# A change to a kernel

A Trainium2 kernel in Tile. Each change is traced through the code before it is run; then its result is given, and at the end why.

## The inputs

From the reference program:

~~~python
D_MODEL = 1024
BATCH = 1
SEQ = 1024
DEPTH = 1
N_MIXERS = 3
EPS = 1e-6
ATTN_GROUPS = ((128, 1), (512, 4), (2048, 16))
ATTN_N_GROUPS = len(ATTN_GROUPS)
ATTN_HEADS_PER_GROUP = 8
ATTN_HEAD_DIM = 64
ATTN_BLOCK = 128
ATTN_GROUP_WIDTH = ATTN_HEADS_PER_GROUP * ATTN_HEAD_DIM
ATTN_IN_WIDTH = ATTN_N_GROUPS * 3 * ATTN_GROUP_WIDTH
CONV_CHANNELS = D_MODEL
CONV_WIDTH = 31
HGRN_EXPAND = 128
HGRN_HEADS = D_MODEL // HGRN_EXPAND
HGRN_KEY_DIM = HGRN_HEADS * HGRN_EXPAND
HGRN_HEAD_V = D_MODEL // HGRN_HEADS
HGRN_VALUE_DIM = HGRN_HEADS * HGRN_HEAD_V
HGRN_CHUNK = 64
FFN_HIDDEN = 2816
FFN_CONV_WIDTH = 3
N_ATTN_LAYERS = len(range(0, DEPTH, N_MIXERS))
N_CONV_LAYERS = len(range(1, DEPTH, N_MIXERS))
N_HGRN_LAYERS = len(range(2, DEPTH, N_MIXERS))
kernel_name = "hybrid_dilated_attn_conformer_hgrn2_trunk"
_drawn_inputs = setup_inputs
def setup_inputs(seed: int = 0) -> dict:
    key = jax.random.key(seed)
    ks = iter(jax.random.split(key, 32))
    D = D_MODEL
    F2 = 2 * FFN_HIDDEN
    def nrm(shape, scale):
        return scale * jax.random.normal(next(ks), shape, jnp.float32)
    def gain(shape):
        return 1.0 + nrm(shape, 0.02)
    return {
        "x": nrm((BATCH, SEQ, D), 1.0),
        "mixer_norm": gain((DEPTH, D)),
        "ffn_norm": gain((DEPTH, D)),
        "attn_w_in": nrm((N_ATTN_LAYERS, D, ATTN_IN_WIDTH), D ** -0.5),
        "attn_q_gain": gain((N_ATTN_LAYERS, ATTN_N_GROUPS, ATTN_HEAD_DIM)),
        "attn_k_gain": gain((N_ATTN_LAYERS, ATTN_N_GROUPS, ATTN_HEAD_DIM)),
        "attn_w_out": nrm((N_ATTN_LAYERS, ATTN_GROUP_WIDTH, D), ATTN_GROUP_WIDTH ** -0.5),
        "conv_w_in": nrm((N_CONV_LAYERS, D, 2 * CONV_CHANNELS), D ** -0.5),
        "conv_b_in": nrm((N_CONV_LAYERS, 2 * CONV_CHANNELS), 0.02),
        "conv_dw_w": nrm((N_CONV_LAYERS, CONV_WIDTH, CONV_CHANNELS), CONV_WIDTH ** -0.5),
        "conv_dw_b": nrm((N_CONV_LAYERS, CONV_CHANNELS), 0.02),
        "conv_ln_g": gain((N_CONV_LAYERS, CONV_CHANNELS)),
        "conv_ln_b": nrm((N_CONV_LAYERS, CONV_CHANNELS), 0.02),
        "conv_w_out": nrm((N_CONV_LAYERS, CONV_CHANNELS, D), CONV_CHANNELS ** -0.5),
        "conv_b_out": nrm((N_CONV_LAYERS, D), 0.02),
        "hgrn_w_in": nrm((N_HGRN_LAYERS, D, 2 * HGRN_KEY_DIM + 2 * HGRN_VALUE_DIM), D ** -0.5),
        "hgrn_lb_logits": nrm((DEPTH, HGRN_KEY_DIM), 1.0),
        "hgrn_norm_g": gain((N_HGRN_LAYERS, HGRN_VALUE_DIM)),
        "hgrn_w_out": nrm((N_HGRN_LAYERS, HGRN_VALUE_DIM, D), HGRN_VALUE_DIM ** -0.5),
        "ffn_w_up": nrm((DEPTH, D, F2), D ** -0.5),
        "ffn_conv_w": nrm((DEPTH, FFN_CONV_WIDTH, F2), FFN_CONV_WIDTH ** -0.5),
        "ffn_conv_b": nrm((DEPTH, F2), 0.02),
        "ffn_w_down": nrm((DEPTH, FFN_HIDDEN, D), FFN_HIDDEN ** -0.5),
    }
def setup_inputs(seed=0):
    import zlib
    import numpy as np
    out = dict(_drawn_inputs(seed))
    spreads = {}
    factors = {'mixer_norm': 8.0,
     'ffn_norm': 3.78,
     'attn_q_gain': 8.0,
     'attn_k_gain': 8.0,
     'ffn_conv_b': 3.773}
    for name, (base, spread) in spreads.items():
        noise = np.random.default_rng([zlib.crc32(name.encode()), seed]).standard_normal(out[name].shape)
        drawn = base * np.exp(spread * noise) if base else spread * noise
        out[name] = __import__('jax').numpy.asarray(drawn.astype(out[name].dtype))
    for name, factor in factors.items():
        out[name] = (out[name] * factor).astype(out[name].dtype)
    return out
~~~

## The kernel

This version passes the check below. Parts that the changes do not touch are left out, as marked.

~~~python
from contextlib import ExitStack
import concourse.bass as bass
import concourse.tile as tile
from concourse import mybir
from concourse.masks import make_identity
from concourse._compat import with_exitstack
F32 = mybir.dt.float32
F32R = mybir.dt.float32r
I32 = mybir.dt.int32
AF = mybir.ActivationFunctionType
ALU = mybir.AluOpType
AX = mybir.AxisListType
PSUM = bass.MemoryType.PSUM
DRAM = bass.MemoryType.DRAM
P = 128
S = 1024
D = 1024
KT = D // P
NH = 8
DH = 64
GW = NH * DH
F = 2816
NF = F // P
EPS = 1e-6
NEG = -1e30
WA = 11
WB = 10
LA = 2
T = dict(v=2.6, vs=0.85, w=3.1, norm=-0.2, val=0.6, kept=3.2, scale=2.5, hT=4.2, hs=4.45, sc=6.45,
         sm=6.5, w0=8.3, ws0=9.35, w1=10.0, ws1=11.95, mw=10.0, a0=12.2, a1=13.3, mo=12.2,
         fin=14.4, t0=4, so0=1.2, so1=1.4, so2=3.2, so3=3.3, to0=-2.2, to=-3.6, n2=3.0, n2s=5.8,
         xf=-9.8, xs=-5.0, xt=-3.5, wp=1, bd=0.5, bh=0)
@with_exitstack
def trunk(ctx: ExitStack, tc: tile.TileContext, x, mixer_norm, ffn_norm, w_in, q_gain, k_gain,
# ... lines 35 to 42 stand in the diff
    half = const.tile([P, 8], F32, name="half")
    nc.gpsimd.memset(half, -0.5)
    mask = const.tile([P, 2, 2, P], F32, name="mask")
    qpos = const.tile([P, 2], F32, name="qpos")
    mask2 = const.tile([P, P], F32, name="mask2")
    cw = const.tile([P, 4, 2 * NF], F32, name="cw")
    par = cw.rearrange("p k f -> p (k f)")[:, :P].bitcast(I32)
    nc.gpsimd.iota(par, pattern=[[1, P]], base=0, channel_multiplier=1)
    nc.vector.tensor_scalar(par, par, 1, None, op0=ALU.bitwise_and)
    nc.vector.tensor_scalar(mask2, par, NEG, None, op0=ALU.mult)
    nc.gpsimd.affine_select(out=mask2, in_=mask2, compare_op=ALU.is_ge, fill=NEG, base=0,
                            pattern=[[-1, P]], channel_multiplier=1)
    gains = const.tile([P, 6], F32, name="gains")
    dram = ctx.enter_context(tc.tile_pool(name="dram", bufs=1, space=DRAM))
    ud = {(g, hf): dram.tile([S, 264], F32, name=f"ud{g}{hf}") for g in range(3) for hf in range(2)}
    od = dram.tile([S, GW], F32, name="od")
    small = ctx.enter_context(tc.tile_pool(name="small", bufs=4))
    def rstd(ss, n, count):
        t = small.tile([P, 8], F32, name="ms")
        r = small.tile([P, 8], F32, name="rs")
        nc.gpsimd.tensor_scalar(t[:, :n], ss, 1.0 / count, EPS, op0=ALU.mult, op1=ALU.add)
        nc.gpsimd.tensor_tensor(r[:, :n], t[:, :n], half[:, :n], op=ALU.pow)
# ... lines 65 to 70 stand in the diff
    PQ = pq.__enter__()
    ppa = tc.tile_pool(name="ppa", bufs=1, space=PSUM, side="right", reuse_waits="tile")
    PA = ppa.__enter__()
    class Normed:
        def __init__(self, i, xt):
            self.i, self.xt = i, xt
            self.n = A.tile([P, D], F32, name="xn", tag="sm", bufs=2)
            ss = small.tile([P, 1], F32, name="ss1")
            nc.scalar.activation(self.n, xt, AF.Square, accum_out=ss)
            self.r = rstd(ss, 1, D)
        def scale(self):
            nc.vector.scalar_tensor_tensor(self.n, self.xt, self.r, gbc, op0=ALU.mult, op1=ALU.mult)
        def turn(self, q):
            pt = PA.tile([P, 4, P], F32, name="xT", tag="s", bufs=2)
            for j in range(4):
                kt = 4 * q + j
                nc.tensor.transpose(pt[:, j], self.n[:, kt * P:(kt + 1) * P], ident)
            dst = (slice(None), slice(4 * q, 4 * q + 4), slice(self.i * P, (self.i + 1) * P))
            nc.scalar.copy(hh[dst], pt)
            nc.vector.tensor_sub(hl[dst], pt, hh[dst].bitcast(F32))
    slot0 = {2: 0, 1: 8, 0: 7}
    def toks(g, t, k, c):
        return t[:, (k + slot0[g]) % (KT + 1), c * P:(c + 1) * P]
    def reorder(g, k):
        for t, copy in ((hh, nc.scalar.copy if k % 2 else nc.vector.tensor_copy), (hl, nc.gpsimd.tensor_copy)):
            src, dst = (t[:, (k + slot0[x]) % (KT + 1)] for x in (g + 1, g))
            if g == 1:
                src = src.rearrange("p (e r b n) -> p e r b n", e=2, r=4, b=2)
                dst = dst.rearrange("p (r b e n) -> p e r b n", e=2, r=4, b=2)
                for e in range(2):
                    copy(dst[:, e], src[:, e])
            else:
                src = src.rearrange("p (r b e c n) -> p b c e r n", r=4, b=2, e=2, c=4)
                dst = dst.rearrange("p (b c e r n) -> p b c e r n", r=4, b=2, e=2, c=4)
                for b in range(2):
                    for e in range(2):
                        copy(dst[:, b, :, e], src[:, b, :, e])
    def rows(g, t, c):
        t = t.rearrange("(n r) c -> r n c", r=8)
        if g == 0:
            return t[:, c * 16:(c + 1) * 16]
        if g == 1:
            r, b = divmod(c, 2)
            return t[r::4, b * 64:(b + 1) * 64]
        return t[c]
    units = [(2, 0), (2, 1), (1, 0), (1, 1), (0, 0), (0, 1)]
    last = {4: 0, 5: 1}
    Ws = {}
    def load_x(i):
        xt = A.tile([P, D], F32, name="xt", tag="wraw", bufs=4)
        nc.sync.dma_start(xt, rows(2, x, i))
        return xt
    raws = {}
    def load_raw(u, kt):
        g, hf = units[u]
        if u == 0 and kt in (3, 4):
            raw = A.tile([P, D], F32, name="raw0", tag="wraw", bufs=4)[:, :768]
            raw = raw.rearrange("p (t c) -> p t c", t=3)
        else:
            raw = AW.tile([P, 3, 256], F32, name="raw", bufs=3)
        src = w_in[kt * P:(kt + 1) * P, g * 3 * GW:(g + 1) * 3 * GW]
        nc.sync.dma_start(raw, src.rearrange("p (t c) -> p t c", t=3)[:, :, hf * 256:(hf + 1) * 256])
        raws[u, kt] = raw
    def load_w(u, kt):
        w = AW.tile([P, 2, 768], F32R, name="w", bufs=WA)
        rv = raws[u, kt].rearrange("p t c -> p (t c)")
        nc.scalar.copy(w[:, 0], rv)
        (nc.vector if kt in (0, 2, 4, 5, 7) else nc.gpsimd).tensor_sub(w[:, 1], rv, w[:, 0].bitcast(F32))
        Ws[u, kt] = w
    class Block:
        def __init__(self, u, n):
            self.u = u
            self.g, self.hf = units[u]
            self.c = n
            self.has_prev = n > 0 if self.g == 0 else self.g == 1 and n % 2 == 1
            self.prev = None
            self.pT, self.pt = {}, {}
        def project(self, k):
            if k == 0:
                self.qk = PQ.tile([P, 512], F32, name="qk", bufs=2)
            a, b = toks(self.g, hh, k, self.c), toks(self.g, hl, k, self.c)
# ... lines 152 to 154 left out
            nc.tensor.matmul(self.qk, b, w[:, 0, :512], start=False, stop=k == KT - 1)
        def project_v(self, k):
            if k == 0:
                self.vp = PA.tile([P, 256], F32, name="vp", bufs=1)
            a, b = toks(self.g, hh, k, self.c), toks(self.g, hl, k, self.c)
# ... lines 160 to 162 left out
            nc.tensor.matmul(self.vp, b, w[:, 0, 512:], start=False, stop=k == KT - 1)
        def norm(self):
            self.qn = A.tile([P, 8, DH], F32, name="qn", bufs=2)
            nc.scalar.activation(self.qn.rearrange("p h d -> p (h d)"), self.qk, AF.Square)
            ss = small.tile([P, 8], F32, name="ss8")
            nc.vector.tensor_reduce(ss, self.qn, axis=AX.X, op=ALU.add)
            self.r = rstd(ss, 8, DH)
        def scale(self):
            nc.vector.tensor_tensor(self.qn, self.qk.rearrange("p (h d) -> p h d", d=DH),
                                    self.r[:, :, None].to_broadcast([P, 8, DH]), op=ALU.mult)
        def values(self):
            self.v = v = A.tile([P, 4, 2, DH], F32R, name="v", bufs=4)
            vv = self.vp.rearrange("p (h d) -> p h d", h=4)
            nc.scalar.copy(v[:, :, 0], vv)
            nc.vector.tensor_sub(v[:, :, 1], vv, v[:, :, 0].bitcast(F32))
        def own(self, z, e):
            hd = slice(e * DH, (e + 1) * DH)
# ... lines 180 to 182 left out
        def kept(self):
            self.kT = kT = A.tile([P, 2, 2, 2 * P], F32R, name="kT", bufs=2)
            for e in range(2):
                hd = slice(e * DH, (e + 1) * DH)
                for z in range(2):
# ... lines 188 to 190 left out
                    elif self.prev.has_prev:
# ... lines 192 to 195 left out
        def heads_T(self):
            self.tr = PA.tile([P, 4, P], F32, name="tr", tag="tr", bufs=2)
            for j in range(4):
                nc.tensor.transpose(self.tr[:, j], self.qn[:, 2 * j:2 * j + 2], ident)
        def heads_split(self):
            g, tr = self.g, self.tr
            self.qT = qT = A.tile([P, 2, 2, P], F32R, name="qT", bufs=2)
            kT = self.kT
            gq, gk = gains[:, g:g + 1], gains[:, 3 + g:4 + g]
            if self.has_prev:
                parts = [(slice(0, P), kT[:, 0, :, P:], kT[:, 1, :, P:])]
            else:
                parts = [(slice(e * DH, (e + 1) * DH), self.own(0, e), self.own(1, e)) for e in range(2)]
            nc.scalar.activation(qT[:, 0], tr[:, 0:2], AF.Copy, scale=gq)
            for hd, high, _ in parts:
                nc.scalar.activation(high, tr[hd, 2:4], AF.Copy, scale=gk[hd])
            nc.vector.scalar_tensor_tensor(qT[:, 1], tr[:, 0:2], gq, qT[:, 0].bitcast(F32),
                                           op0=ALU.mult, op1=ALU.subtract)
            for hd, high, low in parts:
                nc.vector.scalar_tensor_tensor(low, tr[hd, 2:4], gk[hd], high.bitcast(F32),
                                               op0=ALU.mult, op1=ALU.subtract)
        def scores(self):
            self.lo = lo = 0 if self.has_prev else P
            self.nk = 2 if self.has_prev else 1
            sc = [PA.tile([P, 2, 2 * P], F32, name=f"s{e}", tag="s", bufs=2) for e in range(2)]
            for p in range(2):
                for n, (zq, zk) in enumerate(((0, 0), (0, 1), (1, 0))):
# ... lines 223 to 226 left out
                    for e in range(2):
                        hd = slice(e * DH, (e + 1) * DH)
                        nc.tensor.matmul(sc[e][:, p], self.qT[hd, zq, p], self.kT[hd, zk, p],
                                         start=f, stop=l)
            if self.has_prev:
                src = [sc[h % 2][:, h // 2] for h in range(4)]
            else:
                src = [sc[h // 2][:, 0, h % 2 * P:(h % 2 + 1) * P] for h in range(4)]
            self.src = src
        def softmax(self):
            g, hf, c, lo, src = self.g, self.hf, self.c, self.lo, self.src
            if self.u not in last:
                st = A.tile([P, 264], F32, name="ust", bufs=2)
            else:
                self.mt = A.tile([P, 3, 264], F32, name="mt", bufs=2)
                for z, gg in enumerate([gg for gg in range(3) if gg != g]):
                    nc.sync.dma_start(self.mt[:, z], rows(g, ud[gg, hf], c))
                st = self.mt[:, 2]
            self.st = st
            self.sm = sm = A.tile([P, 4, 2 * P], F32, name="sm", tag="sm", bufs=2)
            m = mask[:, g].rearrange("p a b -> p (a b)")[:, lo:] if g < 2 else mask2
            for h in range(4):
                nc.vector.tensor_tensor_reduce(
                    out=sm[:, h, lo:], in0=src[h], in1=m, op0=ALU.add, op1=ALU.min,
                    scale=-1.0, scalar=3e38, accum_out=st[:, 256 + h:257 + h])
                nc.scalar.activation(sm[:, h, lo:], sm[:, h, lo:], AF.Exp, scale=-1.0,
                                     bias=st[:, 256 + h:257 + h], accum_out=st[:, 260 + h:261 + h])
        def weights_T(self, p):
            lo, nk = self.lo, self.nk
            self.pt[p] = pt = PA.tile([P, 2, nk, P], F32, name="pt", tag="tr", bufs=2)
            for e in range(2):
                for j in range(nk):
                    nc.tensor.transpose(pt[:, e, j], self.sm[:, 2 * p + e, lo + j * P:lo + (j + 1) * P],
                                        ident)
        def weights_split(self, p):
            nk, pt = self.nk, self.pt[p]
            self.pT[p] = pT = A.tile([P, 2, 2, nk, P], F32R, name="pT", tag="pt", bufs=2)
            nc.scalar.copy(pT[:, 0], pt)
            nc.vector.tensor_sub(pT[:, 1], pt, pT[:, 0].bitcast(F32))
        def attend(self, p):
            nk, pT = self.nk, self.pT[p]
            vs = (self.prev.v, self.v) if self.has_prev else (self.v,)
            if p == 0:
                self.uo = PA.tile([P, 4, 2, DH], F32, name="u", bufs=1)
# ... lines 271 to 278 left out
        def finish(self):
            g, hf, c, st, uo = self.g, self.hf, self.c, self.st, self.uo
            nc.vector.tensor_reduce(st[:, 0:256].rearrange("p (h d) -> p h d", h=4),
                                    uo.rearrange("p h z d -> p h d z"), axis=AX.X, op=ALU.add)
            if self.u in last:
                self.merge()
            else:
                nc.sync.dma_start(rows(g, ud[g, hf], c), st)
        def merge_weights(self):
            if self.u not in last:
                return
            mt = self.mt
            nm = small.tile([P, 4], F32, name="nm")
            neg, sums = mt[:, :, 256:260], mt[:, :, 260:264]
            nc.vector.tensor_reduce(nm, neg.rearrange("p g h -> p h g"), axis=AX.X, op=ALU.min)
            e = small.tile([P, 3, 4], F32, name="e")
            nc.vector.tensor_tensor(e, nm[:, None, :].to_broadcast([P, 3, 4]), neg, op=ALU.subtract)
            nc.scalar.activation(e, e, AF.Exp)
            z3 = small.tile([P, 3, 4], F32, name="z3")
            nc.gpsimd.tensor_tensor(z3, e, sums, op=ALU.mult)
            z = small.tile([P, 4], F32, name="z")
            nc.gpsimd.tensor_add(z, z3[:, 0], z3[:, 1])
            nc.gpsimd.tensor_add(z, z, z3[:, 2])
            self.e, self.z = e, z
        def merge_others(self):
            if self.u not in last:
                return
            mt = self.mt
            rz = small.tile([P, 4], F32, name="rz")
            nc.vector.reciprocal(rz, self.z)
            self.f = f = small.tile([P, 3, 4], F32, name="f")
            nc.gpsimd.tensor_tensor(f, self.e, rz[:, None, :].to_broadcast([P, 3, 4]), op=ALU.mult)
            self.o3 = o3 = [mt[:, gg, 0:256].rearrange("p (h d) -> p h d", h=4) for gg in range(2)]
            for gg in range(2):
                nc.gpsimd.tensor_tensor(o3[gg], o3[gg], f[:, gg, :, None].to_broadcast([P, 4, DH]),
                                        op=ALU.mult)
            nc.gpsimd.tensor_add(o3[0], o3[0], o3[1])
        def merge(self):
            hf = self.hf
            o = A.tile([P, 4, DH], F32, name="o", bufs=2)
# ... lines 319 to 327 stand in the diff
    xs = {}
    def get_x(i):
        xs[i] = load_x(i)
    def get_gain():
        nc.sync.dma_start(gbc, mixer_norm.to_broadcast([P, D]))
    def first(i):
        xs[i] = Normed(i, xs[i])
    def tp_gains():
        grow = A.tile([P, 4, P], F32, name="grow", tag="qn", bufs=2)[:6, 0]
        for t in range(2):
            nc.sync.dma_start(grow[0:3, t * DH:(t + 1) * DH], q_gain)
            nc.sync.dma_start(grow[3:6, t * DH:(t + 1) * DH], k_gain)
        tp = PA.tile([P, 512], F32, name="tp", tag="tr", bufs=2)
        nc.tensor.transpose(tp[:, :6], grow, ident[:6, :6])
        nc.vector.tensor_scalar(gains[:, 0:3], tp[:, 0:3], DH ** -0.5, None, op0=ALU.mult)
        nc.vector.tensor_copy(gains[:, 3:6], tp[:, 3:6])
    def make_masks():
        places = A.tile([P, 8, P], F32, name="kpos", tag="wraw", bufs=4)
# ... lines 346 to 349 left out
        kp = PA.tile([P, 4, P], F32, name="kp", tag="tr", bufs=2)
        for g in range(2):
            nc.tensor.transpose(kp[:, g], kpos[:, g], ident)
        nc.vector.tensor_copy(qpos, kp[:, 0:2, 0])
        for g in range(2):
            for j, beyond in enumerate((ALU.is_lt, ALU.is_gt)):
                nc.vector.tensor_scalar(mask[:, g, j], kpos[:, g], qpos[:, g:g + 1], NEG, op0=beyond,
                                        op1=ALU.mult)
    blocks = [Block(u, n) for u in range(6) for n in range(8)]
    early = [(-20, -19.6, -19.35, -18), (-19.1, -17.8, -17.65, .5)]
    for i in range(8):
        t = early[i] if i < 2 else (8 * i - 12, 8 * i + T["xf"], 8 * i + T["xs"], 8 * i + T["xt"])
        at(t[0], get_x, i)
        at(t[1], first, i)
        at(t[2], lambda i: xs[i].scale(), i)
        at(t[3], lambda i: xs[i].turn(0), i)
        at(t[3] + .1, lambda i: xs[i].turn(1), i)
    at(-19.4, get_gain)
    at(2.5, tp_gains)
    at(90, make_masks)
    for g, i in ((1, 16), (0, 32)):
        for k in range(KT):
            at(8 * (i - 1) + T["vs"] * (k - 1) + T["v"] + .02, reorder, g, k)
    SP = WA - KT
    for u in range(6):
        wt = {}
        for kt in range(KT):
            if u == 0:
                t = lead = (-19.5, -19.3, -19.2)[kt] if kt < 3 else -18 + .1 * kt
            elif kt < SP:
                t = 64 * u - 32 + T["wp"] + 4 * kt
                lead = t - 3
            else:
                t = 64 * u - KT + max((kt - SP) * T["vs"] + T["v"] + .01, kt - SP + T["w"])
                lead = max(t - 8, 64 * u - KT + (kt - SP - 3) * 1. + T["w"] + .5) if kt < SP + 3 else wt[kt - 3] + .3
            wt[kt] = t
            at(lead, load_raw, u, kt)
            at(t, load_w, u, kt)
    for i, b in enumerate(blocks):
        b.prev = blocks[i - 1] if b.has_prev else None
        for k in range(KT):
            at(8 * i + k, b.project, k)
            at(8 * i + T["vs"] * k + T["v"], b.project_v, k)
        e = 8 * i + 8
        for name, (step, *args) in dict(
                norm=(b.norm,), val=(b.values,), kept=(b.kept,), scale=(b.scale,), hT=(b.heads_T,),
                hs=(b.heads_split,), sc=(b.scores,), sm=(b.softmax,), w0=(b.weights_T, 0),
                ws0=(b.weights_split, 0), w1=(b.weights_T, 1), ws1=(b.weights_split, 1),
                mw=(b.merge_weights,), a0=(b.attend, 0), a1=(b.attend, 1), mo=(b.merge_others,),
# ... lines 399 to 619 stand in the diff
_SQUEEZE = {"x", "attn_w_in", "attn_q_gain", "attn_k_gain", "attn_w_out", "ffn_w_up", "ffn_conv_w",
            "ffn_w_down"}
def kernel(**inputs):
    import numpy as np
    import concourse.bacc as bacc
    from concourse.bass_utils import run_bass_kernel_spmd
    nc = bacc.Bacc("TRN2", target_bir_lowering=False, num_devices=1, dynamic_dma_scratch_size=1024)
    arrays, args = {}, []
    for name in _INS:
        a = np.asarray(inputs[name])
        if name in _SQUEEZE:
            a = a.reshape(a.shape[1:])
        a = np.ascontiguousarray(a)
        arrays[f"in_{name}"] = a
        args.append(nc.dram_tensor(f"in_{name}", a.shape, mybir.dt.from_np(a.dtype),
                                   kind="ExternalInput").ap())
    o = nc.dram_tensor("out", (S, D), F32, kind="ExternalOutput").ap()
    with tile.TileContext(nc) as tc:
        trunk(tc, *args, o)
    r = run_bass_kernel_spmd(nc, [arrays], core_ids=[0])
    return r.results[0]["out"].reshape(1, S, D)
~~~

## The check

Each version is built for the chip and then run in the instruction-level simulator with its race detector on. The run must end, and the outputs must be finite and agree with the reference within bounds. A version can fail by a data race, a semaphore race, a deadlock, NaN or inf, wrong values, a read of memory that it has not written, or a refusal by the build. The simulator fills memory that was never written with NaN and refuses most reads of bytes that still belong to an earlier tile. Tile gives a tile its slot at its first write; tiles of one tag take their slots in the order in which the code first writes them, while other ready work may be reordered; a deadlock over slots is found when the kernel is built. The race detector takes semaphore waits and drains, with what follows from them, as order. Queue order serves between TensorE's matmuls and transposes, except in the row-tile case below; on another engine it does not order a compute instruction's write after an earlier compute instruction's read, whatever the distance. It also counts as data races, when nothing orders them, two engines on one PSUM bank and 32-partition quadrant, reads included; two matmuls from different row tiles of one tiling mode into one bank and quadrant; and two Pool instructions in which different Q7 cores both read or both write the same 16 partitions, the cores being counted from each operand's start partition. A wait on an engine's compute instruction covers its earlier compute instructions. Most reads of SBUF or PSUM bytes last written under another tensor's name are refused, padding included.

## Change 1, to the kernel above

~~~diff
--- before.py
+++ after.py
@@ -35,8 +35,6 @@
           w_out, w_up, conv_w, conv_b, w_down, out):
     nc = tc.nc
     const = ctx.enter_context(tc.tile_pool(name="const", bufs=1))
-    hh = const.tile([P, KT + 1, S], F32R, name="hh")
-    hl = const.tile([P, KT + 1, S], F32R, name="hl")
     ident = const.tile([P, P], F32, name="ident")
     make_identity(nc, ident)
     gbc = const.tile([P, D], F32, name="gbc")
@@ -65,6 +63,8 @@
         return r[:, :n]
     pw = tc.tile_pool(name="pw", bufs=1, side="left", reuse_waits="tile")
     AW = pw.__enter__()
+    hh = AW.tile([P, KT + 1, S], F32R, name="hh")
+    hl = AW.tile([P, KT + 1, S], F32R, name="hl")
     pa = tc.tile_pool(name="pa", bufs=1, side="right", reuse_waits="tile")
     A = pa.__enter__()
     pq = tc.tile_pool(name="pq", bufs=1, space=PSUM, side="left", reuse_waits="tile")
@@ -319,9 +319,8 @@
             nc.vector.tensor_tensor(o, self.st[:, 0:256].rearrange("p (h d) -> p h d", h=4),
                                     self.f[:, 2, :, None].to_broadcast([P, 4, DH]), op=ALU.mult)
             nc.gpsimd.tensor_add(o, o, self.o3[0])
-            self.o = o.rearrange("p h d -> p (h d)")
-            if self is not blocks[-1]:
-                nc.sync.dma_start(rows(self.g, od, self.c)[..., hf * 256:(hf + 1) * 256], self.o)
+            nc.sync.dma_start(rows(self.g, od, self.c)[..., hf * 256:(hf + 1) * 256],
+                              o.rearrange("p h d -> p (h d)"))
     plan = []
     def at(t, f, *args):
         plan.append((t, len(plan), f, args))
@@ -399,221 +398,363 @@
                 fin=(b.finish,)).items():
             late = not b.has_prev and (T["bd"] if name in ("sc", "sm") else T["bh"] if name in ("hT", "hs") else 0)
             at(e + T[name] + late, step, *args)
-    Bs = {}
-    wo = {}
     N = 8 * len(blocks)
+    xd = dram.tile([S, D], F32, name="xd")
+    gd = dram.tile([F, S], F32, name="gd")
+    class M:
+        wo, ol, oT, x1, n2, h = {}, {}, {}, {}, {}, {}
+    def wide(name):
+        return M.B.tile([P, D], F32, name=name, tag="wide", bufs=11)
+    def ring(name, shape):
+        return M.B.tile(shape, F32R, name=name, tag="ring", bufs=12)
     def load_wo(kt):
-        wo[kt] = A.tile([P, D], F32, name="wraw", tag="wraw", bufs=4)
-        nc.sync.dma_start(wo[kt], w_out[kt * P:(kt + 1) * P, :])
+        M.wo[kt] = A.tile([P, D], F32, name="wraw", tag="wraw", bufs=4)
+        nc.sync.dma_start(M.wo[kt], w_out[kt * P:(kt + 1) * P, :])
     def second_phase():
         nonlocal pw
         pw.__exit__(None, None, None)
         pw = tc.tile_pool(name="pb", bufs=1, side="left", reuse_waits="tile")
-        Bs["B"] = B = pw.__enter__()
-        Bs["x1"] = [None] * 8
+        M.B = pw.__enter__()
         nc.sync.dma_start(gbc, ffn_norm.to_broadcast([P, D]))
-    def split_wo(kt):
-        wo[kt] = split(wo[kt], nc.gpsimd if kt == 1 else nc.vector)
-    def split(raw, eng):
-        B = Bs["B"]
-        h = B.tile(list(raw.shape), F32R, name="wh", tag="w", bufs=WB)
-        l = B.tile(list(raw.shape), F32R, name="wl", tag="w", bufs=WB)
+    def split(raw, name, eng):
+        h, l = (ring(name + z, list(raw.shape)) for z in "hl")
         nc.scalar.copy(h, raw)
         eng.tensor_sub(l, raw, h.bitcast(F32))
         return h, l
+    def split_wo(kt):
+        M.wo[kt] = split(M.wo[kt], "wo", nc.gpsimd if kt == 1 else nc.vector)
     def load_x1(i):
-        Bs["x1"][i] = Bs["B"].tile([P, D], F32, name=f"x1_{i}", tag="x1", bufs=8)
-        tc.keep_in_program_order(nc.sync.dma_start(Bs["x1"][i], x[i * P:(i + 1) * P, :]))
-    ols, oTs, n2 = {}, {}, {}
+        M.x1[i] = wide("x1")
+        nc.sync.dma_start(M.x1[i], x[i * P:(i + 1) * P, :])
     def load_o(i):
-        ol = A.tile([P, GW], F32, name="ol", tag="qn", bufs=2)
-        if i < 7:
-            nc.sync.dma_start(ol, od[i * P:(i + 1) * P])
+        if i < 2:
+            ol = A.tile([P, GW], F32, name="ol", tag="qn", bufs=2)
         else:
-            nc.sync.dma_start(ol[:, :256], rows(0, od, i)[..., :256])
-        ols[i] = ol
+            ol = wide("ol")[:, :GW]
+        nc.sync.dma_start(ol, od[i * P:(i + 1) * P, :])
+        M.ol[i] = ol
     def turn_o(i):
         tr = PA.tile([P, 4, P], F32, name="otr", tag="tr", bufs=2)
         for j in range(4):
-            src = blocks[-1].o[:, (j - 2) * P:(j - 1) * P] if i == 7 and j > 1 else ols[i][:, j * P:(j + 1) * P]
-            nc.tensor.transpose(tr[:, j], src, ident)
-        oTs[i] = oT = A.tile([P, 2, 4, P], F32R, name="oT", tag="wraw", bufs=4)
-        h, l = oT[:, 0], oT[:, 1]
-        if i == 7:
-            tr = tr.rearrange("p j (r n) -> p j n r", r=8)
-            h, l = (t.rearrange("p j (n r) -> p j n r", r=8) for t in (h, l))
-        nc.scalar.copy(h, tr)
-        nc.vector.tensor_sub(l, tr, h.bitcast(F32))
+            nc.tensor.transpose(tr[:, j], M.ol[i][:, j * P:(j + 1) * P], ident)
+        M.oT[i] = oT = ring("oT", [P, 2, 4, P])
+        nc.scalar.copy(oT[:, 0], tr)
+        nc.vector.tensor_sub(oT[:, 1], tr, oT[:, 0].bitcast(F32))
     def out_project(i, hf):
         y = PQ.tile([P, 512], F32, name="y", tag="qk", bufs=2)
-        oT = oTs[i]
+        oT = M.oT[i]
         cs = slice(hf * 512, (hf + 1) * 512)
         for kt in range(4):
-            wh, wl = wo[kt]
+            wh, wl = M.wo[kt]
             nc.tensor.matmul(y, oT[:, 0, kt], wh[:, cs], start=kt == 0, stop=False)
             nc.tensor.matmul(y, oT[:, 0, kt], wl[:, cs], start=False, stop=False)
             nc.tensor.matmul(y, oT[:, 1, kt], wh[:, cs], start=False, stop=kt == 3)
-        x1 = Bs["x1"][i]
+        x1 = M.x1[i]
         nc.vector.tensor_add(x1[:, cs], x1[:, cs], y)
+    def norm2(i):
+        M.n2[i] = n = wide("xn")
+        ss = small.tile([P, 1], F32, name="ss1")
+        nc.scalar.activation(n, M.x1[i], AF.Square, accum_out=ss)
+        r = rstd(ss, 1, D)
+        nc.vector.scalar_tensor_tensor(n, M.x1[i], r, gbc, op0=ALU.mult, op1=ALU.mult)
+        nc.sync.dma_start(xd[i * P:(i + 1) * P, :], M.x1[i])
+    def turn2(i, q):
+        if q == 0:
+            M.h[i] = wide("h").rearrange("p (k t) -> p k t", t=P)
+        pt = PA.tile([P, 4, P], F32, name="xT", tag="s", bufs=2)
+        for j in range(4):
+            kt = 4 * q + j
+            nc.tensor.transpose(pt[:, j], M.n2[i][:, kt * P:(kt + 1) * P], ident)
+        nc.scalar.copy(M.h[i][:, 4 * q:4 * q + 4], pt)
+    def make_b1():
+        M.b1 = [M.B.tile([P, 2, 4, 512], F32R, name=f"b1{z}", bufs=1) for z in range(2)]
+    def make_bt():
+        ppe = tc.tile_pool(name="pe", bufs=1, side="right", reuse_waits="tile")
+        M.pe = ppe
+        M.E = ppe.__enter__()
+        M.bt = [M.E.tile([P, 5, 4, 512], F32R, name=f"bt{z}", bufs=1) for z in range(2)]
+    def put(dst, src, eng):
+        nc.scalar.copy(dst[0], src)
+        eng.tensor_sub(dst[1], src, dst[0].bitcast(F32))
+    def even(i):
+        c = slice(i // 2 * P, (i // 2 + 1) * P)
+        put([b[:, :, :, c] for b in M.b1], M.h[i].rearrange("p (a k) t -> p a k t", a=2), nc.gpsimd)
+    def odd(i, step):
+        c = slice(i // 2 * P, (i // 2 + 1) * P)
+        e, o = M.h[i - 1], M.h[i]
+        e0, e1, o0, o1 = e[:, :4], e[:, 4:], o[:, :4], o[:, 4:]
+        if step == 0:
+            put([b[:, 4, :, c] for b in M.bt], o1, nc.vector)
+            nc.vector.tensor_sub(e0, o0, e0)
+            nc.vector.tensor_sub(o0, o1, o0)
+            nc.vector.tensor_sub(o1, o1, e0)
+            nc.vector.tensor_sub(e1, e1, o1)
+        elif step == 1:
+            put([b[:, 0:2, :, c] for b in M.bt], e.rearrange("p (a k) t -> p a k t", a=2), nc.gpsimd)
+        else:
+            put([b[:, 2:4, :, c] for b in M.bt], o.rearrange("p (a k) t -> p a k t", a=2), nc.vector)
+    def conv_consts(step):
+        if step == 0:
+            M.crow = wide("crow").rearrange("p (k j) -> p k j", j=P)[:, :4]
+            nc.sync.dma_start(M.crow[:2 * NF, 0:3], conv_w.rearrange("k (j p) -> j k p", p=P))
+            nc.sync.dma_start(M.crow[:2 * NF, 3], conv_b.rearrange("o (j p) -> (o j) p", p=P))
+            return
+        cp = PA.tile([P, 4, 2 * NF], F32, name="cp", tag="tr", bufs=2)
+        for k in range(4):
+            nc.tensor.transpose(cp[:, k], M.crow[:2 * NF, k], ident[:2 * NF, :2 * NF])
+        nc.vector.tensor_copy(cw, cp)
+    class Pair:
+        def __init__(self, n):
+            self.n = n
+            self.acc = {}
+        def load(self):
+            self.raw = []
+            for j in (self.n, self.n + NF):
+                r = wide("uraw").rearrange("p (k f) -> p k f", f=P)
+                nc.sync.dma_start(r, w_up[:, j * P:(j + 1) * P].rearrange("(k p) f -> p k f", p=P))
+                self.raw.append(r)
+        def first(self):
+            self.X = split(self.raw[0], "wx", nc.gpsimd)
+        def sums(self, step):
+            g, r = self.raw
+            if step == 0:
+                self.sy = s = wide("sy").rearrange("p (k f) -> p k f", f=P)
+                nc.vector.tensor_add(s[:, :4], r[:, :4], r[:, 4:])
+                nc.vector.tensor_sub(s[:, 4:], s[:, :4], g[:, :4])
+            else:
+                self.sz = s = wide("sz").rearrange("p (k f) -> p k f", f=P)
+                nc.vector.tensor_sub(s[:, :4], g[:, 4:], self.sy[:, 4:])
+                nc.vector.tensor_sub(s[:, 4:], g[:, :4], r[:, :4])
+        def second(self):
+            self.Y = split(self.sy, "wy", nc.gpsimd)
+        def third(self):
+            self.Z = split(self.sz, "wz", nc.gpsimd)
+        def fourth(self):
+            v = ring("wv", [P, 2, 4, P])
+            put([v[:, 0], v[:, 1]], self.raw[1][:, 4:], nc.gpsimd)
+            self.V = v[:, 0], v[:, 1]
+        def product(self, p):
+            W, s, (b, j), bank, begin = {
+                1: ("X", 0, ("b1", 0), "a", True), 2: ("X", 4, ("b1", 1), "b", True),
+                5: ("Y", 0, ("bt", 0), "c", True), 6: ("Y", 4, ("bt", 3), "a", False),
+                3: ("Z", 0, ("bt", 4), "c", False), 7: ("Z", 4, ("bt", 2), "a", False),
+                4: ("V", 0, ("bt", 1), "a", False)}[p]
+            if begin:
+                pool, tag, bufs = (M.PL, "b", 2) if bank == "b" or self.n == 0 and bank == "a" else (M.PR, bank, 3)
+                self.acc[bank] = pool.tile([P, 512], F32, name="u" + bank, tag=tag, bufs=bufs)
+            acc, w, a = self.acc[bank], getattr(self, W), getattr(M, b)
+            for k in range(4):
+                for n, (z, y) in enumerate(((0, 0), (0, 1), (1, 0))):
+                    nc.tensor.matmul(acc, w[z][:, s + k], a[y][:, j, k], start=begin and k == 0 and n == 0,
+                                     stop=k == 3 and n == 2, skip_group_check=True)
+            self.evict(p)
+        def part(self, name):
+            return M.E.tile([P, 512], F32, name=name, tag="part", bufs=4)
+        def evict(self, p):
+            acc = self.acc
+            if p == 1:
+                self.p1 = self.part("p1")
+                nc.scalar.copy(self.p1, acc["a"])
+            elif p == 2:
+                u = wide("ug")
+                self.ug, self.g4 = u, u.rearrange("p (j e t) -> p e j t", e=2, t=P)
+                nc.vector.tensor_add(self.g4[:, 0], self.four(self.p1), self.four(acc["b"]))
+            elif p == 5:
+                self.p5 = self.part("p5")
+                nc.scalar.copy(self.p5, acc["c"])
+            elif p == 6:
+                self.u2 = self.part("u2")
+                nc.scalar.copy(self.u2, acc["a"])
+            elif p == 3:
+                nc.vector.tensor_add(self.g4[:, 1], self.four(self.u2), self.four(acc["c"]))
+            elif p == 7:
+                u = wide("uu")
+                self.uu, self.u4 = u, u.rearrange("p (j e t) -> p e j t", e=2, t=P)
+                nc.vector.tensor_add(self.u4[:, 1], self.four(self.p5), self.four(acc["a"]))
+            else:
+                nc.scalar.copy(self.u4[:, 0], self.four(acc["a"]))
+        @staticmethod
+        def four(t):
+            return t.rearrange("p (j t) -> p j t", t=P)
+        def conv(self, up):
+            u, j = (self.uu, self.n + NF) if up else (self.ug, self.n)
+            c = wide("c")
+            nc.scalar.activation(c, u, AF.Identity, scale=cw[:, 2, j:j + 1], bias=cw[:, 3, j:j + 1])
+            for k in (1, 2):
+                nc.vector.scalar_tensor_tensor(c[:, k:], u[:, :S - k], cw[:, 2 - k, j:j + 1], c[:, k:],
+                                               op0=ALU.mult, op1=ALU.add)
+            if up:
+                self.cu = c
+            else:
+                self.cg = c
+        def silu(self):
+            nc.scalar.activation(self.cg, self.cg, AF.Silu)
+        def gate(self):
+            nc.vector.tensor_mul(self.cu, self.cg, self.cu)
+            nc.sync.dma_start(gd[self.n * P:(self.n + 1) * P, :], self.cu)
+    pairs = [Pair(n) for n in range(NF)]
     at(N + 1.05, second_phase)
+    at(N + 1.06, make_b1)
     for kt in range(4):
         at(N - 12, load_wo, kt)
         at(N + T[f"so{kt}"], split_wo, kt)
     for i in range(8):
         t = N + T["t0"] + 6 * i
-        at(t - 8, load_o, i)
+        at(t - 8 if i < 2 else t - 7, load_o, i)
         at(t - 0.3, load_x1, i)
         at(t + T["to"] if i else t + T["to0"], turn_o, i)
         at(t, out_project, i, 0)
         at(t + 3, out_project, i, 1)
-        at(t + T["n2"], lambda i: n2.update({i: Normed(i, Bs["x1"][i])}), i)
-        at(t + T["n2s"], lambda i: n2[i].scale(), i)
-        at(t + (9.2 if i < 6 else 12.1 if i == 6 else 8), lambda i: n2[i].turn(0), i)
-        at(t + (9.3 if i < 6 else 12.2 if i == 6 else 8.1), lambda i: n2[i].turn(1), i)
-    C = 2
-    NC = NF // C
-    tasks = []
-    for c in range(NC):
-        a, b = c * C, c * C + 1
-        if c < NC - 1:
-            tasks += [("up", a)] + [("down", c - 1, i) for i in range(8) if c] + \
-                [("up", NF + a), ("up", b), ("up", NF + b)]
+        at(t + 5.8, norm2, i)
+        for q in range(2):
+            at(t + 9.2 + .1 * q, turn2, i, q)
+        if i % 2 == 0:
+            at(t + 9.4, even, i)
         else:
-            tasks += [("up", a), ("up", NF + a)] + [("down", c - 1, i) for i in range(4)] + \
-                [("up", b), ("up", NF + b)] + [("down", c - 1, i) for i in range(4, 8)] + \
-                [("down", c, i) for i in range(8)]
-    need = []
-    for t in tasks:
-        if t[0] == "up":
-            need.append(t)
-        elif t[2] == 0:
-            need += [("wd", t[1] * C), ("wd", t[1] * C + 1)]
-    have = {}
-    nxt = [0]
-    def fetch(upto, pool, tag, bufs):
-        while nxt[0] <= min(upto, len(need) - 1):
-            k, j = need[nxt[0]]
-            nxt[0] += 1
-            if k == "up":
-                src = w_up[:, j * P:(j + 1) * P].rearrange("(k p) f -> p k f", p=P)
-                raw = pool.tile([P, KT, P], F32, name="uraw", tag=tag, bufs=bufs)
-            else:
-                src = w_down[j * P:(j + 1) * P, :]
-                raw = pool.tile([P, D], F32, name="draw", tag=tag, bufs=bufs)
-            nc.sync.dma_start(raw, src)
-            have[k, j] = split(raw, nc.gpsimd)
-    gates, G = {}, {}
-    us = {}
-    def up_part(ft, t, kts):
-        if ft not in us:
-            odd = len(us) % 2
-            us[ft] = (F.PB if odd else F.PU).tile([P, 2, 512], F32, name=f"u{odd}", tag="up", bufs=1)
-        (wh, wl), u = have["up", ft], us[ft]
-        for kt in kts:
-            for n, (w, a) in enumerate(((wh, hh), (wh, hl), (wl, hh))):
-                nc.tensor.matmul(u[:, t], w[:, kt], a[:, kt, t * 512:(t + 1) * 512],
-                                 start=kt == 0 and n == 0, stop=kt == KT - 1 and n == 2)
-    def up(ft):
-        fetch(need.index(("up", ft)) + LA, F.E, "raw", 3)
-        for t in range(2):
-            up_part(ft, t, range(KT))
-        return activate(ft)
-    def activate(ft):
-        E, u = F.E, us[ft]
-        u = u.rearrange("p a b -> p (a b)")
-        c = E.tile([P, S], F32, name="c", tag="t", bufs=4)
-        nc.scalar.activation(c, u, AF.Identity, scale=cw[:, 2, ft:ft + 1], bias=cw[:, 3, ft:ft + 1])
-        for k in (1, 2):
-            nc.vector.scalar_tensor_tensor(c[:, k:], u[:, :S - k], cw[:, 2 - k, ft:ft + 1], c[:, k:],
-                                           op0=ALU.mult, op1=ALU.add)
-        if ft < NF:
-            nc.scalar.activation(c, c, AF.Silu)
-            gates[ft] = c
-            return []
-        j = ft - NF
-        def gate():
-            nc.vector.tensor_mul(c, gates[j], c)
-            gh = E.tile([P, S], F32R, name="gh", tag="g", bufs=8)
-            gl = E.tile([P, S], F32R, name="gl", tag="g", bufs=8)
-            G[j] = gh, gl
-            nc.scalar.copy(gh, c)
-        def low():
-            gh, gl = G[j]
-            nc.vector.tensor_sub(gl, c, gh.bitcast(F32))
-        return [gate, low]
-    def down(c, i):
-        if i == 0:
-            fetch(need.index(("wd", c * C + 1)) + LA, F.E, "raw", 3)
-        ts = slice(i * P, (i + 1) * P)
-        y = F.PB.tile([P, 2, 512], F32, name="y", tag="dn", bufs=2)
-        for hf in range(2):
-            for n in range(C):
-                j = c * C + n
-                (gh, gl), (wh, wl) = G[j], have["wd", j]
-                cs = slice(hf * 512, (hf + 1) * 512)
-                nc.tensor.matmul(y[:, hf], gh[:, ts], wh[:, cs], start=n == 0, stop=False)
-                nc.tensor.matmul(y[:, hf], gh[:, ts], wl[:, cs], start=False, stop=False)
-                nc.tensor.matmul(y[:, hf], gl[:, ts], wh[:, cs], start=False, stop=n == C - 1)
-        x1 = Bs["x1"]
-        if c < NC - 1:
-            nc.vector.tensor_add(x1[i], x1[i], y.rearrange("p a b -> p (a b)"))
-            return
-        for hf in range(2):
-            cs = slice(hf * 512, (hf + 1) * 512)
-            nc.vector.tensor_add(x1[i][:, cs], x1[i][:, cs], y[:, hf])
-            if i == 7:
-                nc.sync.dma_start(out[ts, cs], x1[i][:, cs])
-        if i < 7:
-            nc.sync.dma_start(out[ts, :], x1[i])
-    class F:
-        pass
-    def conv_consts(step):
-        if step == 0:
-            F.crow = A.tile([P, 4, P], F32, name="crow", tag="qn", bufs=2)
-            nc.sync.dma_start(F.crow[:2 * NF, 0:3], conv_w.rearrange("k (j p) -> j k p", p=P))
-            nc.sync.dma_start(F.crow[:2 * NF, 3], conv_b.rearrange("o (j p) -> (o j) p", p=P))
-            return
-        cp = PA.tile([P, 4, 2 * NF], F32, name="cp", tag="tr", bufs=2)
-        for k in range(4):
-            nc.tensor.transpose(cp[:, k], F.crow[:2 * NF, k], ident[:2 * NF, :2 * NF])
-        nc.vector.tensor_copy(cw, cp)
-    def enter_ffn():
+            for s in range(3):
+                at(max(t + 9.5, N + 16) + .5 * s, odd, i, s)
+    t = N + T["t0"] + 42
+    at(N + 15, lambda: pa.__exit__(None, None, None))
+    at(N + 15.1, make_bt)
+    at(t - 20, conv_consts, 0)
+    at(t - 12, conv_consts, 1)
+    at(t - 10, pairs[0].load)
+    at(t + 3.5, pairs[0].first)
+    at(t + 2, pairs[1].load)
+    def left_banks():
         pq.__exit__(None, None, None)
-        F.pu = tc.tile_pool(name="pu", bufs=1, space=PSUM, side="left", reuse_waits="tile")
-        F.PU = F.pu.__enter__()
-        up_part(0, 0, range(KT - 2))
-    t = N + T["t0"] + 42
-    at(N + T["t0"] + 21, fetch, 0, A, "wraw", 4)
-    at(t - 7.9, conv_consts, 0)
-    at(t + 3.1, fetch, 1, A, "wraw", 4)
-    at(t + 6.3, conv_consts, 1)
-    at(t + 6, enter_ffn)
+        M.pl = tc.tile_pool(name="pl", bufs=1, space=PSUM, side="left", reuse_waits="tile")
+        M.PL = M.pl.__enter__()
+    at(t + 6, left_banks)
+    at(t + 6.1, pairs[0].product, 1)
+    at(t + 6.2, pairs[0].product, 2)
     ET = mybir.EngineType
     ctx.enter_context(tc.manual_schedule(engines={ET.PE, ET.Activation, ET.DVE, ET.Pool}))
     for _, _, f, args in sorted(plan, key=lambda x: x[:2]):
         f(*args)
     ppa.__exit__(None, None, None)
-    pa.__exit__(None, None, None)
-    F.pe = tc.tile_pool(name="pe", bufs=1, side="right", reuse_waits="tile")
-    F.E = F.pe.__enter__()
-    F.pb = tc.tile_pool(name="ppb", bufs=1, space=PSUM, side="right", reuse_waits="tile")
-    F.PB = F.pb.__enter__()
-    fetch(LA, F.E, "raw", 3)
-    up_part(0, 0, range(KT - 2, KT))
-    up_part(0, 1, range(KT))
-    activate(0)
-    later = []
-    for t, after in zip(tasks[1:], tasks[2:] + [None]):
-        if t[0] == "down":
-            down(*t[1:])
-        else:
-            later += up(t[1])
-        if later and (t[0] == "down" or after[0] == "up"):
-            later.pop(0)()
-            if after[0] == "up":
-                while later:
-                    later.pop(0)()
-    for p in (F.pb, F.pu, F.pe, pw):
+    M.pr = tc.tile_pool(name="pr", bufs=1, space=PSUM, side="right", reuse_waits="tile")
+    M.PR = M.pr.__enter__()
+    p0, p1 = pairs[:2]
+    p1.first()
+    p0.sums(0)
+    p0.sums(1)
+    p0.second()
+    p1.product(1)
+    p0.third()
+    p1.product(2)
+    p0.fourth()
+    p1.sums(0)
+    p0.product(5)
+    p1.sums(1)
+    p0.product(6)
+    pairs[2].load()
+    p1.second()
+    p0.product(3)
+    p0.conv(False)
+    p1.third()
+    p0.product(7)
+    p0.silu()
+    p1.product(5)
+    p1.fourth()
+    p0.product(4)
+    p0.conv(True)
+    p1.product(6)
+    p0.gate()
+    pairs[2].first()
+    p1.product(3)
+    pairs[2].sums(0)
+    p1.product(7)
+    pairs[2].sums(1)
+    p1.conv(False)
+    for n in range(2, NF + 1):
+        old, p, new = pairs[n - 1], *((pairs + [None] * 3)[n:n + 2])
+        if p:
+            p.product(1)
+            p.second()
+        if new:
+            new.load()
+        old.silu()
+        old.product(4)
+        old.conv(True)
+        if p is None:
+            old.gate()
+            break
+        p.product(2)
+        p.third()
+        if new:
+            pass
+        p.product(5)
+        old.gate()
+        p.fourth()
+        p.product(6)
+        if new:
+            new.first()
+        p.product(3)
+        if new:
+            new.sums(0)
+        p.product(7)
+        p.conv(False)
+        if new:
+            new.sums(1)
+    raws = {}
+    def load_down(m):
+        h, f = divmod(m, NF)
+        w, g = wide("draw"), wide("graw")[:, :512]
+        nc.sync.dma_start(w, w_down[f * P:(f + 1) * P, :])
+        nc.sync.dma_start(g, gd[f * P:(f + 1) * P, h * 512:(h + 1) * 512])
+        raws[m] = w, g
+    ready = {}
+    def split_down(m):
+        w, g = raws.pop(m)
+        gs = ring("g", [P, 2, 512])
+        put([gs[:, 0], gs[:, 1]], g, nc.vector)
+        ready[m] = gs, split(w, "wd", nc.gpsimd)
+    def down(acc, m, i, first, last):
+        gs, (wh, wl) = ready[m]
+        ts = slice(i * P, (i + 1) * P)
+        for o in range(2):
+            y, cs = acc[i, o], slice(o * 512, (o + 1) * 512)
+            nc.tensor.matmul(y, gs[:, 0, ts], wh[:, cs], start=first, stop=False)
+            nc.tensor.matmul(y, gs[:, 0, ts], wl[:, cs], start=False, stop=False)
+            nc.tensor.matmul(y, gs[:, 1, ts], wh[:, cs], start=False, stop=last)
+    AHEAD, TAIL = 3, 3
+    for m in range(AHEAD):
+        load_down(m)
+    for m in range(AHEAD - 1):
+        split_down(m)
+    for h in range(2):
+        acc = {}
+        for n, (i, o) in enumerate([(i, o) for i in range(4) for o in range(2)]):
+            pool, tag, bufs = (M.PL, "b", 2) if n < 2 else (M.PR, "ac"[n % 2], 3)
+            acc[i, o] = pool.tile([P, 512], F32, name="y", tag=tag, bufs=bufs)
+        for f in range(NF):
+            m = h * NF + f
+            if m + AHEAD < 2 * NF:
+                load_down(m + AHEAD)
+            if m + AHEAD - 1 < 2 * NF:
+                split_down(m + AHEAD - 1)
+            if f == NF - 4:
+                xt = []
+                for i in range(4):
+                    xt.append(wide("x2"))
+                    r = (4 * h + i) * P
+                    nc.sync.dma_start(xt[i], xd[r:r + P, :])
+            if f < NF - TAIL:
+                for i in range(4):
+                    down(acc, m, i, f == 0, False)
+        for i in range(4):
+            for f in range(NF - TAIL, NF):
+                down(acc, h * NF + f, i, False, f == NF - 1)
+            r = (4 * h + i) * P
+            for o in range(2):
+                cs = slice(o * 512, (o + 1) * 512)
+                nc.vector.tensor_add(xt[i][:, cs], xt[i][:, cs], acc[i, o])
+                if h == 1 and i == 3:
+                    nc.sync.dma_start(out[r:r + P, cs], xt[i][:, cs])
+            if h == 0 or i < 3:
+                nc.sync.dma_start(out[r:r + P, :], xt[i])
+    for p in (M.pr, M.pl, M.pe, pw):
         p.__exit__(None, None, None)
 _INS = ["x", "mixer_norm", "ffn_norm", "attn_w_in", "attn_q_gain", "attn_k_gain", "attn_w_out",
         "ffn_w_up", "ffn_conv_w", "ffn_conv_b", "ffn_w_down"]
~~~

### Trace

1. Hunks, in order.
 - `hh`, `hl` leave `const` and go to `AW` (left pool).
 - `merge` now always writes `o` to `od`, the last block included.
 - New DRAM tiles `xd`, `gd`.
 - `pb` gets tags `wide` (11 x 4 KiB) and `ring` (12 x 4 KiB), and `b1`. `pe` gets `bt` and `part` (4).
 - `pa` exits at N+15. The FFN becomes seven products per pair of column tiles, in PSUM pools `pl` (`b`, 2) and `pr` (`a`, 3; `c`, 3).
 - The down projection becomes two passes of 22 tiles with eight accumulators.

2. Lifetime of `hh`, `hl`, `w`. `second_phase` closes `pw` at N+1.05, N=384. The last `project` is at 8*47+7=383, the last `project_v` at 376+5.95+2.6=384.55. Both precede 385.05. Closed.

3. Lifetime of `A`. The exit is at N+15. The last `finish` is at 384+14.4=N+14.4. `load_o` uses `A` only for i<2 (N-4, N+2), with turns at N+1.8 and N+6.4. `split_wo` ends at N+3.3. `crow` and the later `ol` now use `wide`. Closed.

4. Is `od` written before each load? Block (5,i) finishes at N-41.6+8i. `load_o(i)` for i=7 is at N+46-7=N+39, against N+14.4; i=0 is N-4 against N-41.6. `rows(0, od, c)` covers tokens 128c to 128c+127, which are the rows loaded. Tile tracks the DRAM tile. Closed.

5. Space in bytes.
 - First phase, `AW`: 73728+9216+67584=150528. `A`: 8192+16384+4096+8192+8192+4096+2112+6336+8192+2048=67840. Sum 218368, unchanged by moving `hh` and `hl`.
 - Second phase, left: 45056+49152+32768=126976. Right: `bt` 2*40960=81920 and `part` 8192, so 90112. Sum 217088.
 - `const` and `small` are common to both. The new phase is 1280 bytes below one that fits. Between N+1.05 and N+15 the sum is 194816.
 - PSUM: 2+6 banks before and after each swap. Fits.

6. Algebra of the seven products. Let g0,g1 and r0,r1 be the K halves of gate and up weights; e0,e1,o0,o1 those of even and odd token blocks.
 - `sy` = r0+r1, then r0+r1-g0. `sz` = g1-(r0+r1-g0), then g0-r0.
 - `odd` step 0 saves o1 to `bt[4]`, then e0:=o0-e0, o0:=o1-o0, o1:=o1-(o0-e0), e1:=e1-o1. So `bt` 0..4 = T1, -T4, T3, T2, o1.
 - P1=g0e0, P2=g1e1: gate even = P1+P2. P5=S1T1 in `c`. P6=S2T2 onto `a` gives `u2`. P3 onto `c` gives P5+P3; gate odd = u2+P5+P3. P7=S3T3 onto `a`; up odd = p5+that. P4 uses r1 and -T4, so `a` becomes U3-P4 = up even.
 - All four are Winograd's forms. The negative sign is carried by `e1 - o1`. Correct.

7. In-place order in `odd`. `put` of o1 comes before o1 changes; `even(i-1)` reads raw h (t+9.4) before `odd(i,0)`, six units later. `nc.vector.tensor_sub(o0, o1, o0)` comes after e0 used the old o0. The ACT and Pool reads against DVE writes are tracked tile accesses. Closed.

8. Token layout. `b1` and `bt` columns are i//2 blocks of 128. The views `"p (j e t) -> p e j t"` put j,e at token (2j+e)*128, so `conv` sees natural order. `ug` is full after product 3 and `uu` after product 4; `conv(False)` and `conv(True)` follow those. Closed.

9. Accumulation bits. P1 and P5 start with `start=True` over [P,512], one whole bank; P6, P7, P4 and P3 use `start=False` on bits that are set, so they add. The Trainium skill's PSUM page allows a synchronised read in the middle of a group. Each bank holds one tile, so no other start clears it. Each DVE eviction has only one PSUM input. No GpSimd operand is in PSUM: `even`, `split` and `put` on Pool read SBUF. Closed.

10. Does `PL` tag `b` deadlock? Pair 0 puts `a` and `b` there. `p1.product(2)` needs a third `b` tile while pair 0's `a` lives until `p0.product(4)`, later on PE. Pair 0's `b` is finished after `evict(2)`. Slots come from a free pool, so that bank is taken. A strict rotation would deadlock, but allocation is described as from free slots. Closed on that basis.

11. PR slots: `a` holds at most old and new pair, 2 of 3; `c` one. `part`: p1 dies at evict 2, u2 at 3, p5 at 7; at most three of 4.

12. Tag `wide`, 11.
 - N+16: x1_2, xn_1, h0, ol_3: about 5.
 - N+51.8: x1_7, xn_7, h6 and four raws: 7; then `ug` makes 8 at most.
 - Head of the pair section: raw0, raw1, ug0, sy, sz: 7; `ug1` brings 8.
 - Middle trip: raw 2, sy, sz, uu, cg = 6; `second` frees sy; `new.load` gives 7; conv's c 8; uu goes; `ug` 8. Gate and `fourth` return it to 3.
 - Last trip n=22: `p` is None, `old.gate` and break. Closed.

13. Tag `ring`, 12. Eight for wo, up to two oT, then X0 at N+49.5, after out_project(7,1) at N+49. In the pair loop about five are live. Closed.

14. Ring at the down tail. With `TAIL` 3, tiles m=19,20,21 stay until the tail, while `split_down(22)` and `split_down(23)` are issued before it: 5*3=15 against 12. Is this a cycle? ACT's copy for m=23 waits for m=19's slots, and DVE's low part of 23 waits on ACT, ahead of the tail `tensor_add`s. PE's tail matmuls need only splits 19 to 21 and accumulators already held. PE passes `down(i=3, m=19)`, which frees three slots; ACT and DVE go on. The h=1 accumulators then wait on the adds, which now run. No cycle. For h=1 no splits remain beyond 43, so nine are live.

15. `wide` at the tail: x2 four, raws for 23, 24, 25 up to six: 10 of 11. Before the section, `load_down(0..2)` takes six plus cu, cg. Fine.

16. First writers. `crow` writes rows 0:44 of four k and the transposes read those. `graw` and `ol` are read only in the written 512 columns. `b1` is complete at `even(6)`, N+49.4, before product 1 at N+52.1. `bt` is complete at `odd(7,2)`, N+56.5, before `p0.product(5)`, traced after the plan. `xd` and `gd` rows are written whole before their loads are traced. The new DVE operands all start at partition 0.

17. Names. `raws` is rebound after `load_raw` last ran. `M` binds six names to six dicts. `M.PR` is evaluated only after `pr` opens, since pair 0's first products both choose `M.PL`. Precision: every product keeps hi*hi, hi*lo and lo*hi; the few additions amplify error little.

18. Weighing. No fault was found. The riskiest new access is `p1.product(2)` into `PL` tag `b` while pair 0's accumulator still holds the other bank; it closes on `nc.vector.tensor_add(self.g4[:, 0], ...)`, which releases pair 0's `b` bank. Next is the ring overcommit at the tail, closed by PE's independence. The forecast is a pass, with some residue on slot handling.

Verdict before the run: it passes the check (chance of passing: 80 in 100).

### Result

The version passed the check. It also gave the right result on a Trainium2 chip.

## Why change 1 passed

A near version produced NaN or inf:

~~~text
NonfiniteError: od_85 has 32768 nan elements, 50%
~~~

From that version to this one:

~~~diff
--- before.py
+++ after.py
@@ -320,7 +320,6 @@
                                     self.f[:, 2, :, None].to_broadcast([P, 4, DH]), op=ALU.mult)
             nc.gpsimd.tensor_add(o, o, self.o3[0])
-            self.o = o.rearrange("p h d -> p (h d)")
-            if self is not blocks[-1]:
-                nc.sync.dma_start(rows(self.g, od, self.c)[..., hf * 256:(hf + 1) * 256], self.o)
+            nc.sync.dma_start(rows(self.g, od, self.c)[..., hf * 256:(hf + 1) * 256],
+                              o.rearrange("p h d -> p (h d)"))
     plan = []
     def at(t, f, *args):
~~~

The change makes `load_o(7)` read whole rows of `od`: `nc.sync.dma_start(ol, od[i * P:(i + 1) * P, :])`. The old code loaded only `[..., :256]` of those tokens and took the other half from `blocks[-1].o` in SBUF. The last block is unit `(0, 1)`, c = 7, so its half is tokens 896 to 1023, columns 256 to 511. The full-row read is sound only because `merge` now issues its `dma_start` into `od` for every block that it merges.

The near version kept `if self is not blocks[-1]:`. Those 128 x 256 = 32768 elements were then never written, and they are half of the 128 x 512 elements that `load_o(7)` reads. The message gives exactly that count: "od_85 has 32768 nan elements, 50%". The rule comes from the check: the simulator fills unwritten memory with NaN.

In the starting kernel the same guard was harmless, because the 256-column load and the SBUF source in `turn_o` avoided the missing half. In this version the write is traced at N+14.4 and the load at N+39, so Tile orders the load after it.

The trace in hindsight. Step 4 decided it: every `merge` writes `od`, and the last write precedes `load_o(7)`. Step 18 ranked a PSUM slot as riskier than this.

Step 12 has two false counts. "ug1 brings 8": `p0.second`, `p0.third` and `p0.sums(1)` come before `p1.product(2)`, leaving one raw of pair 0, two of pair 1, `ug0` and `ug1`, so 5. "raw 2, sy, sz, uu, cg = 6": `raw[0]` is last read in `sums(1)`, so one raw is live and the count is 5, with a later peak of 7. Both remain under 11.

Step 10 guessed that slots are taken when free rather than in strict rotation; the pass settles that for this build, and also the ring overcommit of step 14.

To carry over. When a change widens a load from a DRAM scratch tensor, check that every part of the wider range is written, and look for guards that skipped a write because the old reader took that part elsewhere.
